# A change to a kernel

A Trainium2 kernel in raw Bass. Each change is traced through the code before it is run; then its result is given, and at the end why.

## The inputs

From the reference program:

~~~python
D_MODEL = 2048
BATCH = 1
SEQ = 256
DEPTH = 1
DEC_BATCH = 8
DEC_SEQ = 4
PAST_LEN = 2048
PAGE_SIZE = 128
HEAD_DIM = 128
N_HEADS_A = 8
N_HEADS_B = 8
N_KV_B = 2
HPG = N_HEADS_B // N_KV_B
D_A = N_HEADS_A * HEAD_DIM
D_B = N_HEADS_B * HEAD_DIM
D_KV_B = N_KV_B * HEAD_DIM
ROPE_DIM = HEAD_DIM // 4
ROPE_THETA = 500000.0
SB_QBLOCK = 128
CMP_LEN = 32
CMP_STRIDE = 16
SLC_BLOCK = 64
N_SELECT = 16
WINDOW = 512
NSA_QBLOCK = 32
WIN_QBLOCK = 128
FORCE_SCORE = 1.0e4
PEER_HEADS = 8
PEER_NKEYS = 128
PEER_N = PEER_NKEYS * PEER_NKEYS
PEER_QDIM = 256
PEER_TOPK = 16
PEER_TBLOCK = 128
ALPHA = (2 * DEPTH) ** 0.25
BETA = (8 * DEPTH) ** -0.25
LN_EPS = 1e-5
IN_SIZES = (D_A, D_A, D_A, D_B, D_KV_B, D_KV_B, D_KV_B, D_KV_B, D_KV_B, D_KV_B, 3 * N_HEADS_B)
VALUE_PARTS = (2, 5, 7, 9)
IN_COLS = 3 * D_A + D_B + 6 * D_KV_B + 3 * N_HEADS_B
kernel_name = "sb_nsa_peer_hybrid_step"
~~~

The reference program's inputs, by name, type and shape:

~~~text
x_prompt: float32 [1, 256, 2048]
x_sample: float32 [8, 4, 2048]
cache_a: float32 [1, 160, 128, 2, 8, 128]
cache_nsa: float32 [1, 160, 128, 4, 2, 128]
state_win: float32 [1, 8, 512, 2, 2, 128]
page_table: int32 [8, 16]
w_in: float32 [1, 2048, 5656]
cmp_pe_k: float32 [1, 32, 128]
cmp_w1_k: float32 [1, 32, 128, 128]
cmp_w2_k: float32 [1, 128, 128]
cmp_pe_v: float32 [1, 32, 128]
cmp_w1_v: float32 [1, 32, 128, 128]
cmp_w2_v: float32 [1, 128, 128]
w_out: float32 [1, 2048, 2048]
ln1_g: float32 [1, 2048]
ln1_b: float32 [1, 2048]
peer_w_query: float32 [1, 2048, 2048]
peer_sub_keys: float32 [1, 2, 128, 128]
peer_u: float32 [1, 16384, 2048]
peer_v: float32 [1, 16384, 2048]
ln2_g: float32 [1, 2048]
ln2_b: float32 [1, 2048]
~~~

## The kernel

This version passes the check below. Parts that the changes do not touch are left out, as marked.

~~~python
from contextlib import ExitStack, contextmanager
import numpy as np
import concourse.bass as bass
from concourse import mybir
F32 = mybir.dt.float32
U32 = mybir.dt.uint32
I32 = mybir.dt.int32
ALU = mybir.AluOpType
ACT = mybir.ActivationFunctionType
AX = mybir.AxisListType
P = 128
DM = 2048
KT = DM // P
NPROMPT = 256
NB, NT = 8, 4
NSMP = NB * NT
T = NPROMPT + NSMP
PAST, PAGE, NPAGE = 2048, 128, 16
HD = 128
NH = 8
NG, HPG = 2, 4
ROPE = 32
SEL_BLOCK, NSEL, NTOP = 64, 33, 16
WIN = 512
NCP = (NPROMPT - 32) // 16 + 1
NCS = (PAST + NT - 32) // 16 + 1
PTOK, PNEW = NPROMPT, NSMP
NGRP = T // NSMP
GROUPS_1 = 5
ROWS_1 = NSMP * (GROUPS_1 - 4)
TOK_1 = P + ROWS_1
ROWS_2 = T - TOK_1
ROWS_P = NPROMPT - TOK_1
# ... lines 34 to 39 left out
SCALE = 1.0 / float(np.sqrt(HD))
ALPHA = 2.0 ** 0.25
EPS = 1e-5
NEG = -1.0e30
# ... lines 44 to 46 left out
QA, KA, VA, QB, KC, VC, KS, VS, KW, VW = 0, 8, 16, 24, 32, 34, 36, 38, 40, 42
NM = 44
ORDER = ([QA + h for h in range(NH)] + [KC, KC + 1, VC, VC + 1] + [KA + h for h in range(NH)] + [VA + h for h in range(NH)]
         + [QB + h for h in range(NH)] + [KS, KS + 1, KW, KW + 1, VS, VS + 1, VW, VW + 1])
ROPED = [[KC, KC + 1], [QB + h for h in range(4)], [QB + h for h in range(4, NH)], [KS, KS + 1, KW, KW + 1]]
# ... lines 52 to 58 stand in the diff
_at = 0
for _name, _n in CONST_COLS.items():
    CONST_AT[_name] = _at
    _at += _n
NCONST = _at
def constants():
    c = np.zeros((P, NCONST), np.float32)
    def put(name, a):
        c[:a.shape[0], CONST_AT[name]:CONST_AT[name] + a.shape[1]] = a
# ... lines 68 to 86 left out
    rows = np.zeros((NSMP, 2, P))
# ... lines 88 to 93 left out
    put("win_add", np.where(np.arange(4)[None, :] <= row_t[:, None], NEG, 0.0))
    q = np.arange(2)[None, :, None] * P + p[:, None, None]
# ... lines 96 to 101 stand in the diff
    put("group", ((p[:, None] // 16 == p[None, :] // 16) & (p[:, None] % NT == p[None, :] % NT)).astype(np.float32))
    s = np.arange(NSEL)
# ... lines 104 to 118 left out
RING = 8
# ... lines 120 to 123 left out
SWAP_AT = {STEP[ms[-1]] + 2: n for n, ms in enumerate(ROPED)}
# ... lines 125 to 130 stand in the diff
TAPS = {taps_tick(kv, i) + piece: (kv, i, piece) for kv in range(2) for i in range(2 * NB) for piece in range(2)}
def item_ticks(after):
# ... lines 133 to 181 left out
    def __init__(self, slots):
        self.slot, self.full, self.used, self.room = {}, {}, {}, {}
        self.n, self.last, self.in_slot = 0, [-1] * slots, [0] * slots
# ... lines 185 to 192 left out
    def __init__(self):
        super().__init__(RING)
        order = []
        for step, m in enumerate(ORDER):
            order.append((("w_in", m), 1))
            for name, at in (("ak", AK_AT), ("av", AV_AT)):
                if step in at:
                    order += [((name, at[step], b4), 2) for b4 in range(4)]
        order += [(("av", i, b4), 2) for i in range(8, 16) for b4 in range(4)]
        order += [(("wo", k), 1) for k in range(16)]
        for key, dmas in order:
            self.add(key, self.n % RING, dmas)
        for k in range(16):
            self.add(("wq", k), k % 4, 1)
class Background(Items):
    def __init__(self):
        super().__init__(4)
        for i in range(4 * NB):
            self.add(("cmp", i // 16, i % 16), 2 + i % 2, 8)
        self.last[0] = self.last[1] = self.n - 1
        k = 0
        for h in range(2):
            for name, count, dmas in (("ks", 8, 8), ("kw", 2, 1), ("vs", 8, 8), ("vw", 2, 1)):
                for i in range(count):
                    self.add((name, h, i), k % 4, dmas)
                    k += 1
        self.attended = self.n
        for name in ("wo", "wq"):
            for i in range(16):
                self.add((name, i), k % 4, 1)
                k += 1
class Chain:
    def __init__(self, eng, sem):
        self.eng, self.sem, self.n, self.loop = eng, sem, 0, None
# ... lines 227 to 231 left out
    def do(self, ins):
        ins.then_inc(self.sem, 1)
        self.n += 1
        self.eng.wait_ge(self.sem, self.value())
    def tell(self, ins, sem, value):
        ins.then_inc(sem, 1)
        self.eng.wait_ge(sem, value)
# ... lines 239 to 247 left out
AT_CONST = 0
AT_SMALL = 2880
AT_H = AT_SMALL + 1344
AT_PROJ = AT_H + 3 * DM
AT_X = AT_PROJ + NM * T
AT_RING = AT_X + KT * T
AT_T = AT_RING + RING * 2048
# ... lines 255 to 257 left out
def hybrid_step(nc, dram, outs):
    stream, later_items = Stream(), Background()
    with ExitStack() as ctx:
        def sem(name):
            return ctx.enter_context(nc.semaphore(name))
        sb = ctx.enter_context(nc.sbuf_tensor("sb", [P, WORDS], F32))
        bank = [ctx.enter_context(nc.psum_tensor(f"bank{i}", [P, 512], F32)) for i in range(8)]
        def words(at, *shape):
            n = int(np.prod(shape))
            v = sb[:, at:at + n]
            if len(shape) == 1:
                return v
            names = " ".join("abcd"[:len(shape)])
            return v.rearrange(f"p ({names}) -> p {names}", **{"abcd"[i]: s for i, s in enumerate(shape)})
        const = {k: words(AT_CONST + a, CONST_COLS[k]) for k, a in CONST_AT.items()}
        ident, ones = const["ident"], const["ones"]
        _small = [AT_SMALL]
        def small(*shape):
            at = _small[0]
            _small[0] += int(np.prod(shape))
            assert _small[0] <= AT_H
# ... lines 279 to 288 stand in the diff
        soft = small(64)
# ... lines 290 to 292 left out
        ln = small(64)
        sub_keys = small(2, P)
        proj = words(AT_PROJ, NM, T)
        x_t = words(AT_X, KT, T)
# ... lines 297 to 303 stand in the diff
        x_pc, e_pc = words(AT_H, 256), words(AT_H + 256, 256)
# ... lines 305 to 344 left out
        v_b = words(AT_H + 2048, 2, 4, P)
        s_pr = [words(at, 2, 2, 2 * P) for at in (AT_H + 3072, AT_T + 6400)]
        p_pr_t = [words(at, 2, 2, 2, P) for at in (AT_H + 4096, AT_T + 7424)]
        p_prc_t = [words(AT_H + 5120 + 256 * k, 2, P) for k in range(2)]
        s_prc = [words(AT_H + 5632 + 32 * k, 2, 16) for k in range(2)]
        pr_max = [words(AT_H + 5696 + 6 * k, 6) for k in range(2)]
        pr_sum = [words(AT_H + 5708 + 6 * k, 6) for k in range(2)]
# ... lines 352 to 355 left out
        SPARSE_BANKS = (bank[2], bank[3]), (bank[6], bank[7])
        STICK_BANKS = (bank[4], bank[5]), (bank[6], bank[7]), (bank[2], bank[3]), (bank[6], bank[7])
        cmp_bank, out_bank = bank[4], bank[5]
        vp_turned, vp_in = sem("vp_turned"), sem("vp_in")
        pb_scored, pb_neg, pb_negc, pb_exp, pb_p, pb_turned, pb_turned_in, pb_cmp_in, pb_pv, pb_out = (sem(n) for n in (
            "pb_scored", "pb_neg", "pb_negc", "pb_exp", "pb_p", "pb_turned", "pb_turned_in", "pb_cmp_in", "pb_pv", "pb_out"))
# ... lines 362 to 368 stand in the diff
        o_a = words(AT_T, 2, 2, 512)
# ... lines 370 to 374 left out
        SPREAD_2 = {246 + k: (8 + k,) for k in range(8)}
# ... lines 376 to 389 stand in the diff
            at = _tail[0]
# ... lines 391 to 416 left out
        vcmp = words(AT_H + 4096, NB, NG * P)
# ... lines 418 to 438 left out
        tok_in, norm_in, sub_in = sem("tok_in"), sem("norm_in"), sem("sub_in")
        wo_evac, ln_mu, ln_sq, ln_var, ln_sd, h_in, h_turned, h_t_in = (sem(n) for n in (
            "wo_evac", "ln_mu", "ln_sq", "ln_var", "ln_sd", "h_in", "h_turned", "h_t_in"))
# ... lines 442 to 450 left out
        v_fresh_in, v_again, saved = sem("v_fresh_in"), sem("v_again"), sem("saved")
# ... lines 452 to 485 left out
        def _(sp):
# ... lines 487 to 528 left out
            def later_pages(key, first, table, chosen=range(8)):
                found = [page(sp, first + j) for j in chosen]
                rows, full = later_room(key)
                for j, pg in zip(chosen, found):
                    sp.dma_start(rows[:, 256 * j:256 * j + 256], table(pg).rearrange("a p n -> (a p) n")).then_inc(full, 16)
            def later_block(key, src):
# ... lines 535 to 540 stand in the diff
                                range(8) if kv == 0 and i < 2 else range(0, 8, 2))
                    if kv and i == 0:
                        sp.wait_ge(later_used, 16)
                        sp.dma_start(w1_one, dram["cmp_w1"][:, 1].rearrange("p (a l) e -> p a l e", a=2)).then_inc(w1_one_in, 16)
# ... lines 545 to 572 left out
        def _(act):
# ... lines 574 to 626 left out
            def values_out():
                for n in range(6):
# ... lines 629 to 636 stand in the diff
                    act.activation(s[:, n // 2, n % 2, 0:nk], s[:, n // 2, n % 2, 0:nk], ACT.Exp, bias=pr_max[u % 2][:, n:n + 1], scale=SCALE,
                                   accum_out=pr_sum[u % 2][:, n:n + 1]).then_inc(pb_exp, 1)
# ... lines 639 to 645 stand in the diff
                                   ).then_inc(pb_turned_in, 1)
            def stick_in(k):
                for j in range(2):
# ... lines 649 to 651 left out
                    act.activation(z_pr[k % 3][:, j], STICK_BANKS[k][j][:, 0:3 * P], ACT.Copy, scale=SCALE).then_inc(pa_z_in, 1)
# ... lines 653 to 672 left out
            stick_in(3)
# ... lines 674 to 682 stand in the diff
                act.activation(o_a[:, 1, c], bank[c][:, :], ACT.Copy).then_inc(o_a_in, 1)
            def norm_square(n, tt, c, junk):
                act.wait_ge(ln_mu, c)
                act.activation(junk[0:n], h_nat[0:n, tt, :], ACT.Square, bias=ln[0:n, 8 + tt:9 + tt],
                               accum_out=ln[0:n, 12 + tt:13 + tt]).then_inc(ln_sq, 1)
# ... lines 688 to 700 left out
            def exp_of_gates(tt, p):
                b = best_s[rows_of[tt], 32 * p:32 * p + 32]
                act.wait_ge(gate_arg, 4 * tt + p + 1)
                act.activation(b, b, ACT.Exp).then_inc(gate_e, 1)
            def gelu_exp16(r):
                act.wait_ge(act_arg, r + 1)
                act.activation(e16, u16, ACT.Exp, scale=-GELU_C).then_inc(act_e, 1)
            def replicate(g, q):
                if g == GROUPS_1 + 2:
# ... lines 710 to 715 stand in the diff
            def score_in(m, tt, count):
                act.wait_ge(s_mm, count)
                own = rows_of[tt]
                act.activation(s_key[tt][own, m, :], bank[5 if (m, tt) == (2, 1) else 2 + m % 2][own, P * tt:P * tt + P], ACT.Copy).then_inc(s_in, 1)
            def first_queries(m):
                act.wait_ge(wq_first, m + 1)
                act.activation(q_t[:, m % 2, 0:P], bank[(0, 5, 1)[m]][:, 0:P], ACT.Copy).then_inc(q_in, 1)
# ... lines 723 to 818 left out
            def background(t):
# ... lines 820 to 824 left out
                if t in CMP_EXP:
# ... lines 826 to 831 stand in the diff
                    pick_sums()
# ... lines 833 to 889 left out
            for t in range(SLOTS_ALL + LAG):
# ... lines 891 to 896 left out
# ... lines 897 to 902 stand in the diff
            act.wait_ge(ln_mu, 7)
            act.activation(words(AT_T, 512), end_rows, ACT.Square, bias=ln[:, 34:35], accum_out=ln[:, 35:36]).then_inc(ln_sq, 1)
            act.wait_ge(ln_var, 7)
            act.activation(ln[:, 37:38], ln[:, 36:37], ACT.Sqrt).then_inc(ln_sd, 1)
# ... lines 907 to 910 left out
        def _(pe):
# ... lines 912 to 1001 left out
            def sample_values(i, j, cs=range(2)):
                half, pp = i // 8, i % 8
                if pp % 2 == 0 and j == 0:
                    pe.wait_ge(z_t_in, 4 * half + pp // 2 + 1)
                if pp == 0 and j == 0:
                    if half:
                        pe.wait_ge(proj_evac, 2 + NM)
                    else:
                        pe.wait_ge(new_dve, 3)
                rows = [arrived("av", i, b4) for b4 in range(4)]
                for c in cs:
                    for b4 in range(4):
                        r = slice(32 * b4, 32 * b4 + 32)
                        mm = pe.matmul(bank[(0 if half else 6) + c][r, :], z_t[:, half, 2 * pp + j, r],
                                       rows[b4][:, 1024 * j + 512 * c:1024 * j + 512 * c + 512],
                                       start=(pp == 0 and j == 0), stop=(pp == 7 and j == 1))
                        if j == 1 and c == 1:
                            mm.then_inc(item_used, 1)
# ... lines 1020 to 1083 left out
            for h in range(NH):
# ... lines 1085 to 1130 stand in the diff
                    pe.wait_ge(new_dve, 5)
# ... lines 1132 to 1176 left out
            sample_values(11, 1)
# ... lines 1178 to 1194 stand in the diff
                for c in range(2):
# ... lines 1196 to 1443 left out
            def out_of(i):
# ... lines 1445 to 1457 stand in the diff
                if c == 0:
                    pe.wait_ge(h_in, 6)
# ... lines 1460 to 1496 left out
            def background(t):
                if t in CMP_TURN:
                    taps_turn(*CMP_TURN[t])
                if t in TAPS:
# ... lines 1501 to 1506 stand in the diff
                    pick_group()
# ... lines 1508 to 1581 left out
        def _(dve):
# ... lines 1583 to 1595 left out
            def gate_of_tokens():
                dve.wait_ge(gate_act, 3)
                ch.do(dve.tensor_scalar_add(smp_gate_tok[0:NSMP], gates_e[0:NSMP, 48:72], 1.0))
# ... lines 1599 to 1604 stand in the diff
                    own = gate_tmp[:, h].rearrange("p (h b) -> p h b", b=3)
# ... lines 1606 to 1608 left out
            def pad_queries():
                dve.wait_ge(proj_evac, 2 + NH)
# ... lines 1611 to 1715 left out
            for n in range(2):
                dve.wait_ge(v_turned, n + 1)
                dve.tensor_copy(v_fresh[0:NSMP, 4 * n:4 * n + 4, :],
# ... lines 1719 to 1733 stand in the diff
                    src = SPARSE_BANKS[u % 2][i][:, :].rearrange("p (r k) -> p r k", r=2)[:, :, 0:nk]
# ... lines 1735 to 1757 stand in the diff
                sv = s.rearrange("p h b n -> p (h b) n")[:, :, 0:nk]
# ... lines 1759 to 1771 stand in the diff
                dve.wait_ge(pa_z_in, 2 * k + 2)
                ch.tell(dve.scalar_tensor_tensor(out=e_pr[k % 3], in0=z, scalar=-1.0, in1=z, op0=ALU.mult, op1=ALU.min), pa_neg, k + 1)
            def stick_soft(k):
                sp = sp_pr[k % 3]
# ... lines 1776 to 1812 left out
            stick_out(3)
# ... lines 1814 to 1826 stand in the diff
                    if h % 4 == 0:
                        dve.wait_ge(o_a_t, 2 * half + h // 4 + 1)
                    rows = proj[:, QA + h, PTOK + 16 * half:PTOK + 16 * half + 16].rearrange("p (b t) -> p b t", t=NT)
                    own = bank[4 + 2 * half + h // 4][:, P * (h % 4):P * (h % 4) + P].rearrange("p (b h t) -> p b h t", b=4, h=NH)[:, :, h]
                    dve.tensor_tensor(rows, rows, own, ALU.add).then_inc(mix_a, 1)
            dve.wait_ge(rows_out, 64)
            ch.do(dve.memset(q_pad, 0.0))
            for g in range(NG):
                dst = q_pad[:, :, g, 16 * g:16 * g + 16].rearrange("p b (h t) -> p b h t", t=NT)
                src = proj[:, QB + HPG * g:QB + HPG * g + HPG, PTOK:T].rearrange("p h (b t) -> p b h t", t=NT)
                ch.do(dve.tensor_copy(dst, src))
            for n, m in enumerate((KS, KW)):
# ... lines 1839 to 1846 stand in the diff
            dve.wait_ge(tok_in, 32)
# ... lines 1848 to 1864 left out
            def norm_var(n, tt, c):
                dve.wait_ge(ln_sq, c)
# ... lines 1867 to 1873 stand in the diff
                dve.wait_ge(ln_sd, c)
# ... lines 1875 to 1881 stand in the diff
# ... lines 1882 to 2090 left out
            def second_rows(n):
# ... lines 2092 to 2094 left out
                hh = h_nat[0:ROWS_2, 2, 512 * n:512 * n + 512]
# ... lines 2096 to 2101 stand in the diff
                    cmp_gelu(*CMP_GELU[s])
# ... lines 2103 to 2208 left out
            dve.wait_ge(saved, 1)
            for s in range(SLOTS_ALL):
# ... lines 2211 to 2213 left out
                    collect(COLLECT[s])
# ... lines 2215 to 2220 stand in the diff
            dve.wait_ge(parts_in, 4)
            dve.wait_ge(norm_copied, 18)
            dve.wait_ge(v_used, SLOTS_ALL)
            ch.tell(dve.scalar_tensor_tensor(out=end_rows, in0=end_rows, scalar=ALPHA, in1=bank[(NGRP - 1) % 2][:, :], op0=ALU.mult, op1=ALU.add,
                                             accum_out=ln[:, 33:34]), group_out, 4 * NGRP - 3)
# ... lines 2226 to 2235 left out
        def _(pool):
# ... lines 2237 to 2249 left out
            pool.dma_start(outs["out_win_v"], dram["win_v"]).then_inc(rows_out, 16)
# ... lines 2251 to 2253 left out
            pool.dma_start(outs["out_a"], proj[:, KA:QB, :]).then_inc(rows_out, 16)
            pool.dma_start(outs["out_n"], proj[:, KC:NM, :]).then_inc(rows_out, 16)
# ... lines 2256 to 2265 stand in the diff
                pool.indirect_dma_start(rows[j % 4], None, dram[table], bass.IndirectOffsetOnAxis(ap=idx, axis=0)).then_inc(full[j % 4], 16)
# ... lines 2267 to 2331 left out
    dram = {k: nc.dram_tensor("in_" + k, a.shape, _mybir.dt.from_np(a.dtype), kind="ExternalInput").ap()
            for k, a in arrays.items()}
# ... lines 2334 to 2350 left out
~~~

## The check

Each version is built for the chip and then run in the instruction-level simulator with its race detector on. The run must end, and the outputs must be finite and agree with the reference within bounds. A version can fail by a data race, a semaphore race, a deadlock, NaN or inf, wrong values, a read of memory that it has not written, or a refusal by the build. The simulator fills memory that was never written with NaN and refuses most reads of bytes that still belong to an earlier tile.

## Change 1, to the kernel above

~~~diff
--- before.py
+++ after.py
@@ -52,7 +52,7 @@
 STEP = {m: step for step, m in enumerate(ORDER)}
 VTILES = list(range(VA, VA + NH)) + [VS, VS + 1, VW, VW + 1]
 CONST_COLS = {"ident": 128, "ones": 128, "new_add": 64, "win_add": 4, "cmp_slc": 33, "group": 128, "lower": NSEL * NSEL,
-              "fold": 32, "iota16": 16,
+              "fold": 32, "iota16": 16, "strip_add": 32, "strip_cmp": 60,
               "suffix": 128, "swap": 128, "strict": 128, "causal": 256, "new_sb": 32, "cmp_add": 30, "cmp_mul": 30,
               "tok_row": 256, "head_row": 8}
 CONST_AT = {}
@@ -96,6 +96,9 @@
     seen = (np.arange(NCP)[None, None, :] * 16 + 31) <= q
     put("cmp_add", np.where(seen, 0.0, NEG).reshape(P, -1))
     put("cmp_mul", seen.astype(np.float32).reshape(P, -1))
+    put("strip_add", np.where(np.arange(32)[None, :] > p[:, None] % 32, NEG, 0.0))
+    at = P + 32 * np.arange(4)[None, :, None] + p[:, None, None] % 32
+    put("strip_cmp", np.where(np.arange(NCP)[None, None, :] * 16 + 31 <= at, 0.0, NEG).reshape(P, -1))
     i, j = np.arange(NCS)[:, None], np.arange(NSEL)[None, :]
     lo, hi = np.maximum(i * 16, j * SEL_BLOCK), np.minimum(i * 16 + 32, (j + 1) * SEL_BLOCK)
     put("cmp_slc", (np.maximum(hi - lo, 0) / 16).astype(np.float32))
@@ -125,6 +128,12 @@
 LAG = 19
 SLOTS_ALL = 32 * NGRP
 TAPS_AT = 10
+FULL_UNITS, EARLY_UNITS, UNITS = 4, 6, 12
+LATE_AT, LATE_STEP = 14, 6
+LATE = {LATE_AT + LATE_STEP * n: EARLY_UNITS + n for n in range(UNITS - EARLY_UNITS)}
+def late_ticks(after):
+    return {t + after: u for t, u in LATE.items()}
+LATE_MASK, LATE_EXP, LATE_NORM, LATE_TURN, LATE_PV, LATE_OUT = (late_ticks(n) for n in (1, 2, 3, 4, 5, 6))
 def taps_tick(kv, i):
     n = 2 * NB * kv + i
     return TAPS_AT + 5 * n // 2
@@ -279,10 +288,11 @@
             return words(at, *shape)
         prompt_kcmp = small(NG, 16)
         prompt_vcmp = small(NG, P)
+        cmp_pe = small(2, 32)
+        prompt_gate = small(2, 24)
         cmp_w2 = small(2, P)
-        cmp_pe = small(2, 32)
         pe_bias = small(2)
-        prompt_gate = small(2, 24)
+        strip_gate = small(4, NG, 3)
         smp_gate_tok = small(24)
         smp_gate = small(2, 3)
         gate_tmp = small(2, 24)
@@ -297,7 +307,7 @@
         ring = [words(AT_RING + 2048 * s, 2048) for s in range(RING)]
         def mix(kt):
             return proj[:, QA + kt, :] if kt < NH else proj[:, QB + kt - NH, :]
-        smp_mix_t = x_t[:, :, PTOK:T]
+        smp_mix_t = words(AT_X + 2 * DM, KT, NSMP)
         pe_prod = words(AT_H, 8, P)
         pe_quarter = words(AT_H + 1024, 4, P)
         pe_part = words(AT_H + 1536, 2, P)
@@ -362,7 +372,43 @@
         pa_z, pa_z_in, pa_neg, pa_log, pa_sp, pa_g, pa_arg, pa_exp, pa_w, pa_pv, pa_out = (sem(n) for n in (
             "pa_z", "pa_z_in", "pa_neg", "pa_log", "pa_sp", "pa_g", "pa_arg", "pa_exp", "pa_w", "pa_pv", "pa_out"))
         def prompt_unit(u):
-            return u // 4, (u // 2) % 2, 2 * (u % 2)
+            return (u // 2) % 2, 2 * (u % 2)
+        k_late = [[words(AT_PROJ + 5376 + 256 * g, 2 * P) for g in range(NG)], [words(AT_PROJ + 5888, 2 * P), words(AT_X + 2560, 2 * P)]]
+        v_late = words(AT_PROJ + 4352, 2, 4, P)
+        kcmp_late, vcmp_late = words(AT_X + 2816, NG, 16), words(AT_X + 2848, NG, P)
+        mix_2a = words(AT_CONST + CONST_AT["suffix"], NH, ROWS_P)
+        mix_2b = words(AT_CONST + CONST_AT["suffix"] + NH * ROWS_P, NG, ROWS_P // 32, HPG, 32)
+        strip_q, strip_q_in = words(AT_H + 5720, NG, HPG, 32), sem("strip_q_in")
+        def mix_2(kt, own):
+            return mix_2a[:, kt, own:own + 32] if kt < NH else mix_2b[:, (kt - NH) // HPG, own // 32, (kt - NH) % HPG, :]
+        def strip_unit(u):
+            return (u - FULL_UNITS) % 2, (u - FULL_UNITS) // 2
+        def exps_done(u):
+            return 5 * min(u, FULL_UNITS) + 3 * max(u - FULL_UNITS, 0)
+        class Strip:
+            def __init__(self, u):
+                self.g, self.j = strip_unit(u)
+                self.nk = P + 32 * (self.j + 1)
+                g, heads = self.g, slice(QB + HPG * self.g, QB + HPG * self.g + HPG)
+                if self.j == 0:
+                    k = u % 2
+                    self.q, self.out = strip_q[:, g], proj[:, heads, P:P + 32]
+                    self.k = [proj[:, KS + g, 0:self.nk], proj[:, KW + g, 0:self.nk]]
+                    self.v, self.kcmp, self.vcmp = v_b, prompt_kcmp, prompt_vcmp
+                    self.scores = SPARSE_BANKS[k][0]
+                    self.cmp, self.cmp_t, self.pv = cmp_bank[:, 0:NCP], cmp_bank[0:NCP, 0:P], out_bank[:, 0:P]
+                    self.s, self.p_t = s_pr[k][:, 0], p_pr_t[k][:, 0]
+                    self.sc, self.p_ct = s_prc[k][:, 0, 0:NCP], p_prc_t[k][0:NCP, 0]
+                    self.max, self.sum = pr_max[k], pr_sum[k]
+                else:
+                    self.q = self.out = mix_2b[:, g, self.j - 1]
+                    self.k = [k_late[n][g][:, 0:self.nk] for n in range(2)]
+                    self.v, self.kcmp, self.vcmp = v_late, kcmp_late, vcmp_late
+                    self.scores = bank[5]
+                    self.cmp, self.cmp_t, self.pv = bank[6][:, 0:NCP], bank[6][0:NCP, P:2 * P], bank[6][:, 2 * P:3 * P]
+                    self.s, self.p_t = words(AT_X, 2, 2 * P), words(AT_X + 512, 2, 2, P)
+                    self.p_ct, self.sc = words(AT_X + 1024, P)[0:NCP], words(AT_X + 1152, NCP)
+                    self.max, self.sum = words(AT_X + 1168, 6), words(AT_X + 1174, 6)
         z_t = words(AT_T, 2, NPAGE, P)
         z_nat = words(AT_T, 2, NPAGE * P)
         sp_nat, e_nat = words(AT_T + 4096, NPAGE * P), words(AT_T + 6144, NPAGE * P)
@@ -376,14 +422,13 @@
         SPREAD = {**SPREAD_1, **SPREAD_2}
         SPREAD_END = {254: 0, 255: 1}
         h_nat = words(AT_H, 3, DM)
-        h_t = x_t
-        norm = words(AT_PROJ + 2304, 2, DM)
+        h_t = words(AT_X, KT, TOK_1)
+        norm = [words(AT_PROJ + 2304, DM), words(AT_T + 6144, DM)]
         norm_2 = words(AT_PROJ + 2048, 2, DM)
         h_t2 = words(AT_PROJ + 2048, KT, ROWS_2)
-        mix_2 = words(AT_CONST + CONST_AT["suffix"], KT, ROWS_P)
         smp_norm = words(AT_PROJ, 2, DM)
         s_key = [words(AT_PROJ, 16, P), words(AT_H + DM, 16, P), words(AT_PROJ, 16, P)]
-        x_half = [words(AT_X, KT, T)[:, :, P * k:P * k + P] for k in range(2)]
+        x_half = [words(AT_X + DM * k, KT, P) for k in range(2)]
         h_rep0, h_rep1 = words(AT_H + 4096, KT, P), words(AT_PROJ + 2048, KT, P)
         _tail = [AT_PROJ + 6144]
         def tail(*shape):
@@ -535,6 +580,7 @@
                 rows, full = later_room(key)
                 sp.dma_start(rows, src).then_inc(full, 16)
             sp.wait_ge(saved, 1)
+            sp.wait_ge(h_in, 5)
             for kv in range(2):
                 for i in range(2 * NB):
                     later_pages(("cmp", kv, i), 8 * i, lambda pg: dram["nsa_t"][bass.ds(pg, 1), kv],
@@ -629,8 +675,26 @@
                     act.wait_ge(vp_turned, n + 1)
                     dst = (v_a[:, n // 2, 4 * (n % 2):4 * (n % 2) + 4] if n < 4 else v_b[:, n - 4])
                     act.activation(dst, bank[4 + n % 4][:, :].rearrange("p (a b) -> p a b", a=4), ACT.Copy).then_inc(vp_in, 1)
+            def strip_exps(u):
+                c = Strip(u)
+                act.wait_ge(pb_neg, u + 1)
+                for br in range(2):
+                    act.activation(c.s[:, br, 0:c.nk], c.scores[:, 2 * P * br:2 * P * br + c.nk], ACT.Exp, bias=c.max[:, br:br + 1], scale=SCALE,
+                                   accum_out=c.sum[:, 1 + br:2 + br]).then_inc(pb_exp, 1)
+                act.wait_ge(pb_negc, u + 1)
+                act.activation(c.sc, c.sc, ACT.Exp, scale=SCALE, accum_out=c.sum[:, 0:1]).then_inc(pb_exp, 1)
+            def strip_turned_in(u):
+                c = Strip(u)
+                for kt in range(2):
+                    rows = slice(0, P if kt == 0 else c.nk - P)
+                    act.wait_ge(pb_turned, 3 * u + 2)
+                    act.activation(c.p_t[rows, kt], c.scores[rows, 2 * P * kt:2 * P * kt + 2 * P].rearrange("p (a b) -> p a b", a=2), ACT.Copy
+                                   ).then_inc(pb_turned_in, 1)
             def sparse_exps(u):
-                nk = P * (prompt_unit(u)[0] + 1)
+                if u >= FULL_UNITS:
+                    strip_exps(u)
+                    return
+                nk = P
                 s, sc = s_pr[u % 2], s_prc[u % 2]
                 act.wait_ge(pb_neg, u + 1)
                 for n in range(4):
@@ -639,7 +703,10 @@
                 act.wait_ge(pb_negc, u + 1)
                 act.activation(sc[:, :, 0:NCP], sc[:, :, 0:NCP], ACT.Exp, scale=SCALE).then_inc(pb_exp, 1)
             def sparse_turned_in(u):
-                nk = P * (prompt_unit(u)[0] + 1)
+                if u >= FULL_UNITS:
+                    strip_turned_in(u)
+                    return
+                nk = P
                 for br in range(2):
                     act.wait_ge(pb_turned, 3 * u + br + 1)
                     act.activation(p_pr_t[u % 2][:, br].rearrange("p k h n -> p (k h n)")[:, 0:2 * nk], SPARSE_BANKS[u % 2][br][:, 0:2 * nk], ACT.Copy
@@ -674,9 +741,9 @@
             stick_log(3)
             sparse_exps(0)
             stick_exp(3)
-            for u in range(8):
+            for u in range(EARLY_UNITS):
                 sparse_turned_in(u)
-                if u < 7:
+                if u < EARLY_UNITS - 1:
                     sparse_exps(u + 1)
             act.wait_ge(item_used, stream.used["av", 15, 3])
             for c in range(2):
@@ -710,6 +777,8 @@
                     act.wait_ge(later_used, later_items.n)
                 elif g >= 4:
                     act.wait_ge(rep_used, g - 1)
+                elif g == 2:
+                    act.wait_ge(pb_pv, UNITS)
                 tile, own = place(g)
                 src = h_nat[own, tile, :].rearrange("p (a b) -> p a b", a=KT)
                 act.activation(replica(g)[32 * q:32 * q + 32], src, ACT.Copy).then_inc(rep_in, 1)
@@ -826,6 +895,8 @@
                     cmp_exp_of(*CMP_EXP[t])
                 if t in CMP_OUT:
                     cmp_out(*CMP_OUT[t])
+                if t in LATE_EXP:
+                    strip_exps(LATE_EXP[t])
                 if t == PICK_AT + 4:
                     pick_exps()
                 elif t == PICK_AT + 10:
@@ -897,6 +968,8 @@
                 background(t)
                 if LAG - 1 <= t < SLOTS_ALL + LAG - 1:
                     diagonal_of(t - LAG + 1)
+                if t in LATE_TURN:
+                    strip_turned_in(LATE_TURN[t])
                 for item in ODD_PAGES.get(t, ()):
                     odd_rows(*item)
             act.activation(ln[:, 40:41], ones[:, 0:1], ACT.Sqrt)
@@ -1085,46 +1158,89 @@
                 mm = pe.matmul(bank[3][:, NSMP * h:NSMP * h + NSMP], v_fresh[0:NSMP, h, :], z_new[0:NSMP, h, :], start=True, stop=True,
                                skip_group_check=True)
             mm.then_inc(new_pe, 1)
+            def strip_scores(u):
+                c = Strip(u)
+                for br in range(2):
+                    pe.matmul(c.scores[:, 2 * P * br:2 * P * br + c.nk], c.q.rearrange("p h t -> p (h t)"), c.k[br], start=True, stop=True, skip_group_check=True)
+                pe.matmul(c.cmp, c.q.rearrange("p h t -> p (h t)"), c.kcmp[:, c.g, 0:NCP], start=True, stop=True, skip_group_check=True).then_inc(pb_scored, 1)
+            def strip_turned(u):
+                c = Strip(u)
+                pe.wait_ge(pb_p, 2 * u + 2)
+                for kt in range(2):
+                    n = P if kt == 0 else c.nk - P
+                    for br in range(2):
+                        at = 2 * P * kt + P * br
+                        mm = pe.transpose(c.scores[0:n, at:at + P], c.s[:, br, P * kt:P * kt + n], ident)
+                    mm.then_inc(pb_turned, 1)
+            def strip_turned_cmp(u):
+                c = Strip(u)
+                pe.transpose(c.cmp_t, c.sc, ident).then_inc(pb_turned, 1)
+            def strip_values(u):
+                c = Strip(u)
+                pe.wait_ge(pb_turned_in, 2 * u + 2)
+                pe.wait_ge(pb_cmp_in, u + 1)
+                pe.wait_ge(pb_out, u)
+                for kt in range(2):
+                    n = P if kt == 0 else c.nk - P
+                    for br in range(2):
+                        pe.matmul(c.pv, c.v[0:n, kt, 2 * br + c.g, :], c.p_t[0:n, kt, br], start=(kt == 0 and br == 0), stop=False, skip_group_check=True)
+                pe.matmul(c.pv, c.vcmp[0:NCP, c.g, :], c.p_ct, start=False, stop=True, skip_group_check=True).then_inc(pb_pv, 1)
+            def late_scores(u):
+                if u == EARLY_UNITS:
+                    pe.wait_ge(saved, 1)
+                else:
+                    pe.wait_ge(pb_turned_in, 2 * u)
+                    pe.wait_ge(pb_out, u)
+                strip_scores(u)
             def sparse_scores(u):
-                qt, g, h0 = prompt_unit(u)
-                nk = P * (qt + 1)
                 if u < 2:
                     pe.wait_ge(pa_out, (6, 8)[u])
                 else:
                     pe.wait_ge(pb_turned_in, 2 * (u - 1))
                     pe.wait_ge(pb_cmp_in, u - 1)
+                if u >= FULL_UNITS:
+                    pe.wait_ge(strip_q_in, NG)
+                    strip_scores(u)
+                    return
+                g, h0 = prompt_unit(u)
+                nk = P
                 for i in range(2):
-                    q = proj[:, QB + HPG * g + h0 + i, P * qt:P * qt + P]
+                    q = proj[:, QB + HPG * g + h0 + i, 0:P]
                     bk = SPARSE_BANKS[u % 2][i]
                     pe.matmul(bk[:, 0:nk], q, proj[:, KS + g, 0:nk], start=True, stop=True, skip_group_check=True)
                     pe.matmul(bk[:, 256:256 + nk], q, proj[:, KW + g, 0:nk], start=True, stop=True, skip_group_check=True)
                     mm = pe.matmul(cmp_bank[:, 16 * i:16 * i + NCP], q, prompt_kcmp[:, g, 0:NCP], start=True, stop=True, skip_group_check=True)
                 mm.then_inc(pb_scored, 1)
             def sparse_turned(u):
-                qt = prompt_unit(u)[0]
+                if u >= FULL_UNITS:
+                    strip_turned(u)
+                    return
                 pe.wait_ge(pb_p, 2 * u + 2)
                 for br in range(2):
-                    for kt in range(qt + 1):
-                        for i in range(2):
-                            at = P * (2 * kt + i)
-                            mm = pe.transpose(SPARSE_BANKS[u % 2][br][:, at:at + P], s_pr[u % 2][:, i, br, P * kt:P * kt + P], ident)
+                    for i in range(2):
+                        mm = pe.transpose(SPARSE_BANKS[u % 2][br][:, P * i:P * i + P], s_pr[u % 2][:, i, br, 0:P], ident)
                     mm.then_inc(pb_turned, 1)
             def sparse_turned_cmp(u):
-                if u < 7:
+                if u < EARLY_UNITS - 1:
                     pe.wait_ge(pb_negc, u + 2)
+                if u >= FULL_UNITS:
+                    strip_turned_cmp(u)
+                    return
                 for i in range(2):
                     mm = pe.transpose(cmp_bank[0:NCP, P * i:P * i + P], s_prc[u % 2][:, i, 0:NCP], ident)
                 mm.then_inc(pb_turned, 1)
             def sparse_values(u):
-                qt, g, h0 = prompt_unit(u)
+                if u >= FULL_UNITS:
+                    strip_values(u)
+                    return
+                g, h0 = prompt_unit(u)
                 pe.wait_ge(pb_turned_in, 2 * u + 2)
                 pe.wait_ge(pb_cmp_in, u + 1)
                 if u:
                     pe.wait_ge(pb_out, u)
                 out = out_bank[:, 0:2 * P]
                 for br in range(2):
-                    for kt in range(qt + 1):
-                        pe.matmul(out, v_b[:, kt, 2 * br + g, :], p_pr_t[u % 2][:, br, kt], start=(br == 0 and kt == 0), stop=False)
+                    pe.matmul(out, v_b[:, 0, 2 * br + g, :], p_pr_t[u % 2][:, br, 0], start=(br == 0), stop=False)
                 pe.matmul(out, prompt_vcmp[0:NCP, g, :], p_prc_t[u % 2][0:NCP], start=False, stop=True).then_inc(pb_pv, 1)
             def stick_scores(k):
                 if k == 2:
@@ -1178,17 +1294,16 @@
             stick_values(3)
             sample_values(12, 0)
             sparse_scores(1)
-            for u in range(8):
+            for u in range(EARLY_UNITS):
                 sparse_turned(u)
-                if u < 7:
-                    sample_values((25 + u) // 2, (25 + u) % 2, (0,))
+                sample_values((25 + u) // 2, (25 + u) % 2, (0,))
                 sparse_turned_cmp(u)
-                if u < 7:
-                    sample_values((25 + u) // 2, (25 + u) % 2, (1,))
-                if u < 6:
+                sample_values((25 + u) // 2, (25 + u) % 2, (1,))
+                if u < EARLY_UNITS - 2:
                     sparse_scores(u + 2)
                 sparse_values(u)
-            pe.wait_ge(pb_out, 8)
+            sample_values(15, 1)
+            pe.wait_ge(pb_out, EARLY_UNITS)
             pe.wait_ge(pa_out, 8)
             for half in range(2):
                 pe.wait_ge(o_a_in, 2 * half + 2)
@@ -1445,13 +1560,14 @@
                 n, kq = i // 4, i % 4
                 w = later_arrived(("wo", i)).rearrange("p (k c) -> p k c", k=4)
                 if i == 0:
+                    pe.wait_ge(pb_out, UNITS)
                     pe.wait_ge(mix_nsa, 4)
                     pe.wait_ge(turned_in, 12)
                 for kt in range(4):
                     at = 4 * kq + kt
                     first, last = kq == 0 and kt == 0, kq == 3 and kt == 3
                     for own in range(0, ROWS_2, 32):
-                        rows = mix_2[:, at, own:own + 32] if own < ROWS_P else smp_mix_t[:, at, :]
+                        rows = mix_2(at, own) if own < ROWS_P else smp_mix_t[:, at, :]
                         mm = pe.matmul(bank[2 + n][own:own + 32, :], rows, w[:, kt, :], start=first, stop=last, skip_group_check=True)
                 mm.then_inc(later_used, 1)
             def turn_second(c):
@@ -1501,6 +1617,13 @@
                     taps(*TAPS[t])
                 if t in CMP_SECOND:
                     second(*CMP_SECOND[t])
+                if t in LATE_TURN:
+                    strip_turned(LATE_TURN[t])
+                    strip_turned_cmp(LATE_TURN[t])
+                if t in LATE_PV:
+                    strip_values(LATE_PV[t])
+                if t in LATE:
+                    late_scores(LATE[t])
                 if t == PICK_AT:
                     pick_scores()
                 elif t == PICK_AT + 8:
@@ -1599,6 +1722,10 @@
                 ch.tell(dve.reciprocal(smp_gate_tok[0:NSMP], smp_gate_tok[0:NSMP]), gate_tok, 1)
                 ch.do(dve.tensor_scalar_add(gate_tmp, gates_e[:, 0:48].rearrange("p (a b) -> p a b", a=2), 1.0))
                 ch.do(dve.reciprocal(prompt_gate, gate_tmp))
+                for j in range(4):
+                    own = prompt_gate[32 * j:32 * j + 32, 1].rearrange("p (g h b) -> p g h b", g=NG, h=HPG)
+                    for h in range(HPG):
+                        ch.do(dve.tensor_copy(strip_gate[32 * h:32 * h + 32, j], own[:, :, h, :]))
             def gate_of_rows():
                 dve.wait_ge(gate_rows, 1)
                 for h in range(2):
@@ -1719,15 +1846,48 @@
                                 bank[3 - n][0:NSMP, :].rearrange("p (a b) -> p a b", a=4)).then_inc(v_fresh_in, 1)
             dve.wait_ge(new_pe, 3)
             ch.tell(dve.tensor_copy(proj[:, QA:QA + NH, PTOK:T], bank[3][:, 0:256].rearrange("p (h n) -> p h n", h=NH)), new_dve, 5)
+            for g in range(NG):
+                dve.tensor_copy(strip_q[:, g], proj[:, QB + HPG * g:QB + HPG * g + HPG, P:TOK_1]).then_inc(strip_q_in, 1)
             causal = const["causal"]
             cmp_add = const["cmp_add"].rearrange("p (q n) -> p q n", q=2)
             cmp_mul = const["cmp_mul"].rearrange("p (q n) -> p q n", q=2)
             strict = const["strict"][:, None, None, :].to_broadcast([P, 2, 2, P])
             def diagonal(t):
                 return t.rearrange("p h (a n) -> p h a n", a=3)[:, :, 0:3:2, :]
+            def strip_mask(u):
+                c = Strip(u)
+                dve.wait_ge(pb_scored, u + 1)
+                scores = c.scores.rearrange("p (r k) -> p r k", r=2)
+                diag_keys = scores[:, :, c.nk - 32:c.nk]
+                ch.do(dve.tensor_tensor(diag_keys, diag_keys, const["strip_add"][:, None, :].to_broadcast([P, 2, 32]), ALU.add))
+                ch.do(dve.tensor_reduce(c.max[:, 0:2], scores[:, :, 0:c.nk], AX.X, ALU.max))
+                ch.tell(dve.tensor_scalar(c.max[:, 0:2], c.max[:, 0:2], -SCALE, None, ALU.mult), pb_neg, u + 1)
+                ch.do(dve.tensor_tensor(c.sc, c.cmp, const["strip_cmp"][:, NCP * c.j:NCP * c.j + NCP], ALU.add))
+                ch.do(dve.tensor_reduce(c.max[:, 2:3], c.sc, AX.X, ALU.max))
+                ch.tell(dve.tensor_scalar(c.sc, c.sc, c.max[:, 2:3], None, ALU.subtract), pb_negc, u + 1)
+            def strip_norm(u):
+                c = Strip(u)
+                dve.wait_ge(pb_exp, exps_done(u + 1))
+                f = c.sum[:, 0:3]
+                ch.do(dve.tensor_scalar_max(f, f, 1e-30))
+                ch.do(dve.reciprocal(f, f))
+                ch.do(dve.tensor_tensor(f, f, strip_gate[:, c.j, c.g, :], ALU.mult))
+                s = c.s[:, :, 0:c.nk]
+                ch.tell(dve.tensor_tensor(s, s, c.sum[:, 1:3, None].to_broadcast([P, 2, c.nk]), ALU.mult), pb_p, 2 * u + 1)
+                ch.tell(dve.tensor_scalar(c.sc, c.sc, c.sum[:, 0:1], None, ALU.mult), pb_p, 2 * u + 2)
+            def strip_cmp_in(u):
+                c = Strip(u)
+                dve.wait_ge(pb_turned, 3 * u + 3)
+                dve.tensor_copy(c.p_ct, c.cmp_t).then_inc(pb_cmp_in, 1)
+            def strip_out(u):
+                c = Strip(u)
+                dve.wait_ge(pb_pv, u + 1)
+                ch.tell(dve.tensor_copy(c.out, c.pv.rearrange("p (a b) -> p a b", a=HPG)), pb_out, u + 1)
             def sparse_mask(u):
-                qt, g, h0 = prompt_unit(u)
-                nk = P * (qt + 1)
+                if u >= FULL_UNITS:
+                    strip_mask(u)
+                    return
+                nk = P
                 s, mx = s_pr[u % 2], pr_max[u % 2]
                 dve.wait_ge(pb_scored, u + 1)
                 for i in range(2):
@@ -1735,23 +1895,26 @@
                     ch.do(dve.tensor_tensor(s[:, i, :, 0:nk], src, causal[:, None, 2 * P - nk:].to_broadcast([P, 2, nk]), ALU.add))
                 src = cmp_bank[:, 0:32].rearrange("p (h n) -> p h n", n=16)[:, :, 0:NCP]
                 sc = s_prc[u % 2][:, :, 0:NCP]
-                ch.do(dve.tensor_tensor(sc, src, cmp_add[:, qt, None, :].to_broadcast([P, 2, NCP]), ALU.add))
+                ch.do(dve.tensor_tensor(sc, src, cmp_add[:, 0, None, :].to_broadcast([P, 2, NCP]), ALU.add))
                 ch.do(dve.tensor_reduce(mx[:, 0:4].rearrange("p (a b) -> p a b", a=2), s[:, :, :, 0:nk], AX.X, ALU.max))
                 ch.tell(dve.tensor_scalar(mx[:, 0:4], mx[:, 0:4], -SCALE, None, ALU.mult), pb_neg, u + 1)
                 ch.do(dve.tensor_reduce(mx[:, 4:6], sc, AX.X, ALU.max))
                 ch.tell(dve.tensor_tensor(sc, sc, mx[:, 4:6, None].to_broadcast([P, 2, NCP]), ALU.subtract), pb_negc, u + 1)
             def sparse_norm(u):
-                qt, g, h0 = prompt_unit(u)
-                nk = P * (qt + 1)
+                if u >= FULL_UNITS:
+                    strip_norm(u)
+                    return
+                g, h0 = prompt_unit(u)
+                nk = P
                 s, sums = s_pr[u % 2], pr_sum[u % 2]
                 sc = s_prc[u % 2][:, :, 0:NCP]
                 dve.wait_ge(pb_exp, 5 * u + 5)
-                ch.do(dve.tensor_tensor(sc, sc, cmp_mul[:, qt, None, :].to_broadcast([P, 2, NCP]), ALU.mult))
+                ch.do(dve.tensor_tensor(sc, sc, cmp_mul[:, 0, None, :].to_broadcast([P, 2, NCP]), ALU.mult))
                 ch.do(dve.tensor_reduce(sums[:, 4:6], sc, AX.X, ALU.add))
                 ch.do(dve.tensor_scalar_max(sums, sums, 1e-30))
                 ch.do(dve.reciprocal(sums, sums))
                 at = 3 * (HPG * g + h0)
-                gate = prompt_gate[:, qt, at:at + 6].rearrange("p (h b) -> p h b", b=3)
+                gate = prompt_gate[:, 0, at:at + 6].rearrange("p (h b) -> p h b", b=3)
                 f = sums[:, 0:4].rearrange("p (h b) -> p h b", b=2)
                 ch.do(dve.tensor_tensor(f, f, gate[:, :, 1:3], ALU.mult))
                 ch.do(dve.tensor_tensor(sums[:, 4:6], sums[:, 4:6], gate[:, :, 0], ALU.mult))
@@ -1759,13 +1922,19 @@
                 ch.tell(dve.tensor_tensor(sv, sv, sums[:, 0:4, None].to_broadcast([P, 4, nk]), ALU.mult), pb_p, 2 * u + 1)
                 ch.tell(dve.tensor_tensor(sc, sc, sums[:, 4:6, None].to_broadcast([P, 2, NCP]), ALU.mult), pb_p, 2 * u + 2)
             def sparse_cmp_in(u):
+                if u >= FULL_UNITS:
+                    strip_cmp_in(u)
+                    return
                 dve.wait_ge(pb_turned, 3 * u + 3)
                 dve.tensor_copy(p_prc_t[u % 2][0:NCP], cmp_bank[0:NCP, 0:256].rearrange("p (a b) -> p a b", a=2)).then_inc(pb_cmp_in, 1)
             def sparse_out(u):
-                qt, g, h0 = prompt_unit(u)
+                if u >= FULL_UNITS:
+                    strip_out(u)
+                    return
+                g, h0 = prompt_unit(u)
                 dve.wait_ge(pb_pv, u + 1)
                 at = QB + HPG * g + h0
-                ch.tell(dve.tensor_copy(proj[:, at:at + 2, P * qt:P * qt + P], out_bank[:, 0:2 * P].rearrange("p (a b) -> p a b", a=2)),
+                ch.tell(dve.tensor_copy(proj[:, at:at + 2, 0:P], out_bank[:, 0:2 * P].rearrange("p (a b) -> p a b", a=2)),
                         pb_out, u + 1)
             def stick_neg(k):
                 z = z_pr[k % 3]
@@ -1814,13 +1983,13 @@
             sparse_mask(1)
             sparse_cmp_in(0)
             sparse_norm(1)
-            for u in range(8):
-                if u < 6:
+            for u in range(EARLY_UNITS):
+                if u < EARLY_UNITS - 2:
                     sparse_mask(u + 2)
                 sparse_out(u)
-                if u < 7:
+                if u < EARLY_UNITS - 1:
                     sparse_cmp_in(u + 1)
-                if u < 6:
+                if u < EARLY_UNITS - 2:
                     sparse_norm(u + 2)
             for half in range(2):
                 for h in range(NH):
@@ -1839,8 +2008,16 @@
                 ch.do(dve.tensor_copy(k_new[:, n], proj[:, m:m + NG, PTOK:T]))
             dve.wait_ge(mix_a, 16)
             ch.do(dve.tensor_copy(smp_mix_t[:, 0:NH, :], proj[:, QA:QA + NH, PTOK:T]))
-            for k, m in enumerate((QA, QB)):
-                ch.do(dve.tensor_copy(mix_2[:, NH * k:NH * k + NH, :], proj[:, m:m + NH, TOK_1:NPROMPT]))
+            ch.do(dve.tensor_copy(kcmp_late, prompt_kcmp))
+            ch.do(dve.tensor_copy(vcmp_late[0:NCP], prompt_vcmp[0:NCP]))
+            for n, m in enumerate((KS, KW)):
+                for g in range(NG):
+                    ch.do(dve.tensor_copy(k_late[n][g], proj[:, m + g, 0:NPROMPT]))
+            ch.do(dve.tensor_copy(v_late, v_b))
+            ch.do(dve.tensor_copy(mix_2a, proj[:, QA:QA + NH, TOK_1:NPROMPT]))
+            for g in range(NG):
+                late = proj[:, QB + HPG * g:QB + HPG * g + HPG, TOK_1:NPROMPT].rearrange("p h (j t) -> p j h t", t=32)
+                ch.do(dve.tensor_copy(mix_2b[:, g], late))
             dve.wait_ge(v_again, 1)
             ch.do(dve.memset(v_new, 0.0))
             ch.tell(dve.tensor_copy(v_new[0:NSMP], bank[2][0:NSMP, :].rearrange("p (a b) -> p a b", a=4)), saved, 1)
@@ -1867,7 +2044,7 @@
                 v = ln[0:n, 12 + tt:13 + tt]
                 ch.tell(dve.tensor_scalar(v, v, 1.0 / DM, EPS, ALU.mult, ALU.add), ln_var, c)
             def norm_gain(n, tt, gain, part):
-                ch.do(dve.scalar_tensor_tensor(out=part[0:n], in0=h_nat[0:n, tt, :], scalar=ln[0:n, 8 + tt:9 + tt], in1=gain[0:n, 0, :],
+                ch.do(dve.scalar_tensor_tensor(out=part[0:n], in0=h_nat[0:n, tt, :], scalar=ln[0:n, 8 + tt:9 + tt], in1=gain[0][0:n],
                                                op0=ALU.add, op1=ALU.mult))
             def norm_offset(n, tt, gain, part, c, done, count, pieces):
                 sd = ln[0:n, 16 + tt:17 + tt]
@@ -1875,7 +2052,7 @@
                 ch.do(dve.reciprocal(sd, sd))
                 for k in range(pieces):
                     at = slice(DM // pieces * k, DM // pieces * (k + 1))
-                    ch.tell(dve.scalar_tensor_tensor(out=h_nat[0:n, tt, at], in0=part[0:n, at], scalar=sd, in1=gain[0:n, 1, at],
+                    ch.tell(dve.scalar_tensor_tensor(out=h_nat[0:n, tt, at], in0=part[0:n, at], scalar=sd, in1=gain[1][0:n, at],
                                                      op0=ALU.mult, op1=ALU.add), done, count + k)
             def norm_scale(n, tt, gain, c, done, count):
                 x, sd, mu = h_nat[0:n, tt, :], ln[0:n, 16 + tt:17 + tt], ln[0:n, 8 + tt:9 + tt]
@@ -2096,6 +2273,12 @@
                 ch.tell(dve.scalar_tensor_tensor(out=hh, in0=hh, scalar=ALPHA, in1=bank[2 + n][0:ROWS_2, :], op0=ALU.mult, op1=ALU.add,
                                                  accum_out=ln[0:ROWS_2, 28 + n:29 + n]), wo_evac, 8 + n + 1)
             def background(s):
+                if s in LATE_OUT:
+                    strip_out(LATE_OUT[s])
+                if s in LATE_MASK:
+                    strip_mask(LATE_MASK[s])
+                if s in LATE_NORM:
+                    strip_norm(LATE_NORM[s])
                 if s in CMP_SUM:
                     cmp_sums(*CMP_SUM[s])
                 if s in CMP_GELU:
@@ -2215,6 +2398,8 @@
                 if s >= 18 and s % 16 == 2:
                     act_finish(s // 16 - 1)
                 gather_dot(s)
+                if s in LATE_TURN:
+                    strip_cmp_in(LATE_TURN[s])
                 if s % 16 == 15:
                     act_start(s // 16)
             act_finish(2 * NGRP - 1)
@@ -2256,10 +2441,11 @@
             pool.wait_ge(o_a_t, 4)
             pool.wait_ge(mix_a, 16)
             pool.dma_start(h_nat[:, 0, :], dram["tokens"][0:P]).then_inc(tok_in, 16)
+            pool.wait_ge(saved, 1)
             pool.dma_start(h_nat[0:ROWS_1, 1, :], dram["tokens"][P:TOK_1]).then_inc(tok_in, 16)
             pool.wait_ge(rows_out, 64)
             for i in range(2):
-                pool.dma_start(norm[:, i, :], dram["norms"][i:i + 1, :].to_broadcast([P, DM])).then_inc(norm_in, 16)
+                pool.dma_start(norm[i], dram["norms"][i:i + 1, :].to_broadcast([P, DM])).then_inc(norm_in, 16)
             pool.wait_ge(chosen, 1)
             pool.wait_ge(item_used, stream.used["wo", 15])
             def gather(table, rows, idx, full, j):
~~~

### Trace

1. Hunks in order.
- Constants: `strip_add` (32) and `strip_cmp` (60) enter before `suffix`; tables filled; LATE tick tables.
- `small`: `cmp_pe`, `prompt_gate` moved up, `strip_gate` (24) added.
- `smp_mix_t`, `h_t`, `x_half`, `norm` re-addressed; `k_late`, `v_late`, `kcmp_late`, `vcmp_late`, `mix_2a`, `mix_2b`, `strip_q`, class `Strip` new.
- SP: `h_in` 5 wait. ACT: strip exps and turn-ins, loop of 6, wait `pb_pv` 12 at group 2, late ticks.
- PE: strip functions, loop of 6, `sample_values(15, 1)` after it, `out_of` waits `pb_out` 12, late ticks.
- DVE: gates, `strip_q`, strip functions, copies before `saved`, list-style gain, late ticks.
- Pool: `saved` wait, `norm[i]`.

2. Constant space. The old columns total 2618; with 92 more, 2710, below AT_SMALL = 2880. `suffix` starts at 1622 + 92 = 1714. `mix_2a` is 8·96 = 768 words and `mix_2b` 2·3·4·32 = 768, so they end at 3250, which is 370 words into `small`. Does this strike live data? Order there: `prompt_kcmp` 32, `prompt_vcmp` 256 (288), `cmp_pe` 64 (352), `prompt_gate` 48 (400), `cmp_w2` from 400. The first two are copied to `kcmp_late` and `vcmp_late` by `ch.do` before `mix_2a` is written. Only the second half of `prompt_gate` has been copied to `strip_gate`; the words struck lie in its first half, whose reader, `sparse_norm` of the full units, DVE has finished before these copies. `cmp_w2` and `strip_gate` lie beyond. The last readers of `cmp_pe` are left out. `strip_add` and `strip_cmp` lie below 1714 and survive for the late units. The total of `small` with 24 more cannot be formed.

3. AT_X (4608 words). `h_t` 0..2560; `k_late[1][1]` 2560..2816; `kcmp_late` ..2848; `vcmp_late` ..3104; `smp_mix_t` 4096..4608; `x_half` 0..2048 and 2048..4096. Late scratch occupies 0..1180, inside `h_t`. Can it be written while PE reads `h_t`? The first write is `strip_mask(6)` after `dve.wait_ge(pb_scored, 7)`; PE raises that in its tick loop, after the first-stage queries in program order. The Trainium skill's TensorE page states that MATMULs start and complete in program order, so earlier reads are finished. ACT then follows `pb_neg`.

4. `x_half[1]` overlaps `k_late[1][1]`, `kcmp_late` and `vcmp_late`. ACT's `elif g == 2: act.wait_ge(pb_pv, UNITS)` holds replicas of groups 2 and later until all twelve value products end. Which group uses which replica is left out, though the `g >= 4` wait for `rep_used` g−1 fits two alternating buffers from group 2. The last PV is at tick 14 + 6·5 + 5 = 49, and group 2's slots begin at 64; the emission tick of `replicate(2)` is left out. An emission before tick 49 would block ACT for ever; no printed line shows one.

5. AT_PROJ. `v_late` 4352..5376, `k_late` 5376..6144, in KA/VA columns (2304..6912). Those are stored by `out_a`; DVE passes `dve.wait_ge(rows_out, 64)` before the copies. `norm[0]` is 2304..4352, ending exactly at `v_late`. The tail starts at 6144. `norm_2` spans 2048..6144 and would hit the late keys; its load is left out.

6. AT_H and AT_T. `v_b` (AT_H+2048..3072) is copied to `v_late` before `saved`, and the tile-1 token DMA now waits `saved`. Tile 0 stops at 2048. `strip_q` is 5720..5976, just after `pr_sum[1]` (5714..5720), and below 6144. `norm[1]` at AT_T+6144..8192 covers `s_pr[1]` and part of `p_pr_t[1]`; its DMA follows `saved`, which follows `strip_out(5)`, thus `pb_pv` 6. SP's pages then wait `h_in` 5, and the second rows wait for 6, so 5 marks the first stage. SP needs nothing later of itself to get there by the printed order.

7. Early loop, u = 0..5. Units 0–3 are full, (g,h0) = (0,0),(0,2),(1,0),(1,2). Unit 4 is g 0, j 0, nk 160, bank 2; unit 5 is g 1, bank 6. PE at loop u = 2 issues `sparse_scores(4)`: waits `pb_turned_in` 6, `pb_cmp_in` 3, `strip_q_in` 2. DVE: `strip_mask(4)`, `out(2)`, `cmp_in(3)`, `norm(4)`. `cmp_in(3)` needs PE's `turned_cmp(3)`, which needs `pb_negc` 5, given by `strip_mask(4)` already. At u = 3, scores 5 need `pb_turned_in` 8 and `pb_cmp_in` 4, both from unit 3. `turned_cmp(4)` needs `pb_negc` 6 from `strip_mask(5)`. No circle.

8. Counts. `exps_done(5)` = 20 + 3 = 23, `exps_done(12)` = 20 + 24 = 44; each strip gives three `pb_exp`. `pb_turned`: two from kt, one from cmp; ACT waits 3u+2, DVE 3u+3. `pb_turned_in` 2 and `pb_p` 2 per unit. Samples: 25..30 in the loop, then (15,1) = 31, so the `item_used` total is unchanged.

9. Strip arithmetic and collisions. `diag_keys` is nk−32..nk, masked with column > p%32; `strip_cmp` uses 128+32j+p%32. Sums (cmp, slc, win) meet `strip_gate` in the order b 0,1,2, with row 32h+t from 32j+t. Every strip row sees compressed key 0, so no zero-sum case is lost. ACT reads scores in PSUM after `pb_neg`; DVE then reads only the cmp bank, 4 or 6, so no shared bank. PE overwrites scores after `pb_p`. The in-place add has one PSUM input and an fp32 output, legal under the PSUM page's rule of one PSUM tensor input.

10. Operands. kt 1 transposes give n = 32..128 rows; `strip_turned_in` copies only rows 0..nk−P, and the value matmul reads the same rows, so nothing unwritten is used. `vcmp_late` is copied and read at 0:15 only. `mix_2b` has four dims, within "abcd". `c.scores.rearrange` acts on the whole bank handle rather than on `[:, :]`; the handle offers `rearrange` in the language's usage.

11. Late schedule, u = 6: scores tick 14, mask 15, exps 16, norm 17, turn 18, PV 19, out 20. u = 7 at tick 20: PE waits `pb_turned_in` 14 and `pb_out` 7; `strip_out(6)` stands first in DVE's tick-20 background, needing only PE tick 19. At turn, ACT's copy follows its diagonal, and DVE's `strip_cmp_in` follows `gather_dot`, both waiting on PE tick 18, which waits on DVE tick 17. u = 11 runs 44..50. Bank 6 holds cmp, cmp_t and pv: PV waits `pb_cmp_in`, next scores wait `pb_out`. Other background users of banks 5 and 6 in ticks 14..50 are left out.

12. Second projection. `out_of(0)` waits `pb_out` 12; `mix_2(kt, own)` picks j−1 = own//32 and head (kt−8)%4, the places `strip_out` writes. `mix_2b` is both q and out; PV completion follows the score reads.

13. `gain[0][0:n]` suits the list `norm`; on an AP such as `norm_2` it would index partitions. Callers of `norm_gain` and `norm_offset` are left out; `norm_scale` stays separate, consistent with APs going there.

14. Weighing. No printed line gives a fault. The riskiest new access is the late scratch and keys in AT_X, closed by PE's in-order `pb_scored` at the start and `act.wait_ge(pb_pv, UNITS)` at the end. What remains is unseen bank use and the tick of `replicate(2)`. The forecast is a pass; a race would be the next likeliest outcome.

Verdict before the run: it passes the check (chance of passing: 70 in 100).

### Result

The version passed the check. It also gave the right result on a Trainium2 chip.

## Why change 1 passed

A near version failed with a data race:

~~~text
PsumBankConflict: PSUM bank conflict (core 0): Activation READ(bank2) and the earlier PE WRITE(bank2) both use PSUM bank 2, partitions 0-31, and nothing orders them: the earlier instruction is PE instruction #1762 and engine Activation is only synchronized with PE instructions through #1760.
Prior Instruction I-15458 :  PE Matmult out=[dt.float32@bank2_set+384:[[512, 32], [1, 128]]] in=[dt.float32@sb_set:[[53200, 128], [1, 128]], dt.float32@sb_set+7680:[[53200, 128], [1, 32]]] start_tensor_calc=True stop_tensor_calc=True is_transpose=True tile_size=(128, 32) tile_position=(0, 0)  update:S[pb_turned]++1
[cut]
~~~

From that version to this one (the hunks that bear on the fault; 7 others are left out):

~~~diff
--- before.py
+++ after.py
@@ -688,5 +688,5 @@
                 for kt in range(2):
                     rows = slice(0, P if kt == 0 else c.nk - P)
-                    act.wait_ge(pb_turned, 3 * u + kt + 1)
+                    act.wait_ge(pb_turned, 3 * u + 2)
                     act.activation(c.p_t[rows, kt], c.scores[rows, 2 * P * kt:2 * P * kt + 2 * P].rearrange("p (a b) -> p a b", a=2), ACT.Copy
                                    ).then_inc(pb_turned_in, 1)
~~~

The tightest place is `strip_turned_in`. A strip unit puts both key tiles in one bank (`c.scores`): `strip_turned` transposes kt 0 into columns 0–255 and kt 1 into 256–511. ACT's kt 0 copy reads the first half, and PE may still be filling the second unless a wait forbids it.

In the near version ACT waited `3 * u + kt + 1`, so for kt 0 only the first increment. The message's write is 32 rows at `bank2_set+384`: kt 1, br 1. Its source offset 7680 equals AT_H + 3072 + 384, inside `s_pr[0]`, so unit 4. It increments `pb_turned`. PE issued two transposes after #1760, the last kt 0 one, and ACT knew only #1760. The message cuts the reader's line, but in the code shown the only ACT read of bank 2 that waits for just the kt 0 increment is the kt 0 copy.

`act.wait_ge(pb_turned, 3 * u + 2)` makes both copies wait for the kt 1 increment, after which the strip code on PE leaves that bank alone until ACT has copied: `strip_turned_cmp` writes the cmp bank, in the early loop `sample_values` writes banks 0 and 1, and `strip_values` waits for `pb_turned_in`. Disjoint columns do not help: the Trainium skill's PSUM page makes bank × quadrant the unit, and a PE write with an ACT read there raises an error with mostly wrong read data. The rule is the page's; the message applies it to partitions 0–31. The near version on a chip: not run.

The trace in hindsight. The forecast was right. Step 8 writes down the deciding wait, "ACT waits 3u+2", but only as a count: no step asks whether the kt 0 copy could read a bank while PE writes kt 1 there. Step 9's bank check covers the exps and the DVE reads, not that pair. 

Steps 2, 4, 5, 11 and 13 rested on left-out lines: the last `cmp_pe` readers, the tick of `replicate(2)`, the `norm_2` load, other users of banks 5 and 6, callers of `norm_gain`. Step 6's reading of `h_in` 5 and step 10's `rearrange` on the bank handle were guesses. The pass shows the build accepts the handle, and that the checker found no race or deadlock from the rest.

To carry over. When a change packs two PE-written pieces into one PSUM bank, check that another engine's read of the first piece waits for the last PE write to that bank and quadrant, not just for the piece it reads, or that the PE writes it does not wait for themselves wait until that read is done.
